# A change to a kernel

A Trainium2 kernel in raw Bass. Each change is traced through the code before it is run; then its result is given, and at the end why.

## The inputs

From the reference program:

~~~python
D_MODEL = 1024
BATCH = 1
SEQ = 1024
DEPTH = 1
MIX_WIDTH = D_MODEL
POOL_WINDOWS = (2, 4, 8, 16)
N_POOL_GROUPS = 4
POOL_WIDTH = D_MODEL // 4
POOL_GROUP = POOL_WIDTH // N_POOL_GROUPS
CONV_WIDTH = D_MODEL // 4
CONV_HEADS = 4
CONV_K = 3
HEAD_DIM = 64
N_Q_HEADS = (D_MODEL // 2) // HEAD_DIM
N_KV_HEADS = 2
GQA_GROUP = N_Q_HEADS // N_KV_HEADS
Q_WIDTH = N_Q_HEADS * HEAD_DIM
KV_WIDTH = N_KV_HEADS * HEAD_DIM
WINDOW = 128
BLOCK = 128
IN_SIZES = (POOL_WIDTH, CONV_WIDTH, CONV_WIDTH, CONV_WIDTH, Q_WIDTH, KV_WIDTH, KV_WIDTH)
IN_WIDTH = POOL_WIDTH + 3 * CONV_WIDTH + Q_WIDTH + 2 * KV_WIDTH
D_FF = 2816
EPS = 1e-6
NEG_INF = -1e30
kernel_name = "hybrid_pool_conv_swa_sink_block"
_drawn_inputs = setup_inputs
def setup_inputs(seed: int = 0) -> dict:
    key = jax.random.key(seed)
    ks = jax.random.split(key, 16)
    f32 = jnp.float32
    def nrm(k, shape, scale):
        return jax.random.normal(k, shape, f32) * scale
    def gain(k, width):
        return 1.0 + 0.1 * jax.random.normal(k, (DEPTH, width), f32)
    return {
        "x": nrm(ks[0], (BATCH, SEQ, D_MODEL), 1.0),
        "norm_mix_pre": gain(ks[1], D_MODEL),
        "w_in": nrm(ks[2], (DEPTH, D_MODEL, IN_WIDTH), D_MODEL ** -0.5),
        "pool_w": nrm(ks[3], (DEPTH, N_POOL_GROUPS, POOL_GROUP, POOL_GROUP), POOL_GROUP ** -0.5),
        "pool_scale": gain(ks[4], POOL_WIDTH),
        "conv_w": nrm(ks[5], (DEPTH, CONV_K, CONV_WIDTH), CONV_K ** -0.5),
        "attn_sinks": nrm(ks[6], (DEPTH, N_Q_HEADS), 0.5),
        "w_o": nrm(ks[7], (DEPTH, MIX_WIDTH, D_MODEL), MIX_WIDTH ** -0.5),
        "norm_mix_post": gain(ks[8], D_MODEL),
        "norm_ffn_pre": gain(ks[9], D_MODEL),
        "ffn_w_up": nrm(ks[10], (DEPTH, D_MODEL, 2 * D_FF), D_MODEL ** -0.5),
        "ffn_conv_w": nrm(ks[11], (DEPTH, CONV_K, 2 * D_FF), CONV_K ** -0.5),
        "ffn_conv_b": nrm(ks[12], (DEPTH, 2 * D_FF), 0.02),
        "ffn_w_down": nrm(ks[13], (DEPTH, D_FF, D_MODEL), D_FF ** -0.5),
        "norm_ffn_post": gain(ks[14], D_MODEL),
    }
def setup_inputs(seed=0):
    import zlib
    import numpy as np
    out = dict(_drawn_inputs(seed))
    spreads = {}
    factors = {'attn_sinks': 8.0, 'ffn_conv_b': 3.532}
    for name, (base, spread) in spreads.items():
        noise = np.random.default_rng([zlib.crc32(name.encode()), seed]).standard_normal(out[name].shape)
        drawn = base * np.exp(spread * noise) if base else spread * noise
        out[name] = __import__('jax').numpy.asarray(drawn.astype(out[name].dtype))
    for name, factor in factors.items():
        out[name] = (out[name] * factor).astype(out[name].dtype)
    return out
~~~

## The kernel

This version passes the check below. Parts that the changes do not touch are left out, as marked.

~~~python
from contextlib import ExitStack
import concourse.bass as bass
import numpy as np
from concourse import mybir
F32 = mybir.dt.float32
F32R = mybir.dt.float32r
U32 = mybir.dt.uint32
ALU = mybir.AluOpType
ACT = mybir.ActivationFunctionType
AX = mybir.AxisListType
P = 128
SEQ = 1024
DM = 1024
KD = DM // P
NT = SEQ // P
HALF = 512
# ... lines 17 to 19 left out
NF = DFF // P
HD = 64
NH = 8
EPS = 1e-6
# ... lines 24 to 39 left out
PLAIN = 3
SEVEN = NF - PLAIN
HK = NF // 2
DOWN_PRODUCTS = ((1, 0, True), (2, 0, False), (7, 4, True), (5, 0, True), (6, 0, False),
                 (3, 0, False), (4, 4, False))
STEPS = 7 * HK
# ... lines 46 to 51 left out
def build(nc, consts, x, norm_mix_pre, w_in, pool_w, pool_scale, conv_w, attn_sinks, w_o,
          norm_mix_post, norm_ffn_pre, ffn_w_up, ffn_conv_w, ffn_conv_b, ffn_w_down,
          norm_ffn_post, out):
    x2_dram = nc.dram_tensor("x2_dram", (SEQ, DM), F32, kind="Internal").ap()
    act_dram = nc.dram_tensor("act_dram", (DFF, SEQ), F32, kind="Internal").ap()
    r_dram = {i: nc.dram_tensor(f"r{i}_dram", (HK * P, HALF), F32, kind="Internal").ap()
              for i in (4, 5, 6, 7)}
    s_dram = {i: nc.dram_tensor(f"s{i}_dram", (HK * P, HALF), F32, kind="Internal").ap()
              for i in (1, 2, 3, 4)}
    w_down = ffn_w_down[0]
    w_down_blocks = {(d, k): w_down[k * HK * P:(k + 1) * HK * P, d * HALF:(d + 1) * HALF]
                     for d in range(2) for k in range(2)}
    x_d, out_d = x[0], out[0]
# ... lines 65 to 68 left out
    with ctx:
        def alloc(stack, name, shape, dt=F32):
            return stack.enter_context(nc.sbuf_tensor(name, shape, dt))
        def sem(name):
            return ctx.enter_context(nc.semaphore(name))
# ... lines 74 to 78 left out
        sumsq = alloc(ctx, "sumsq", [P, 32])
        meansq = alloc(ctx, "meansq", [P, 32])
        rstd = alloc(ctx, "rstd", [P, 32])
        half_sums = alloc(ctx, "half_sums", [P, 8])
# ... lines 83 to 85 left out
        wraw = alloc(ctx, "wraw", [P, RAW, DM])
        whi = alloc(ctx, "whi", [P, SPLIT, DM], F32R)
        wlo = alloc(ctx, "wlo", [P, SPLIT, DM], F32R)
        gain_a = alloc(ctx, "gain_a", [P, DM])
        h1 = ExitStack()
        k_hi = alloc(h1, "k_hi", [P, 2, SEQ], F32R)
        k_lo = alloc(h1, "k_lo", [P, 2, SEQ], F32R)
        mix_pc = alloc(h1, "mix_pc", [P, NT, 4, P])
        q_parts = alloc(h1, "q_parts", [P, NT, NH, P], F32R)
        h1.close()
        h1b = ExitStack()
        alloc(h1b, "under_mix_att", [P, NT * KD * P])
        mix_att = alloc(h1b, "mix_att", [P, NT, 2, 4, P])
        h1b.close()
        h2 = ExitStack()
        h2hi = alloc(h2, "h2hi", [P, NT, KD, P], F32R)
        h2lo = alloc(h2, "h2lo", [P, NT, KD, P], F32R)
        h2.close()
# ... lines 104 to 111 stand in the diff
        hhi = alloc(x1, "hhi", [P, NT, KD, P], F32R)
        hlo = alloc(x1, "hlo", [P, NT, KD, P], F32R)
        wo_hi = hhi[:].rearrange("p t k c -> p t (k c)")
        wo_lo = hlo[:].rearrange("p t k c -> p t (k c)")
        xa = ExitStack()
        xin = alloc(xa, "xin", [P, 3, DM])
        hrow_a = alloc(xa, "hrow_a", [P, 2, DM])
        xa.close()
        xb_ = ExitStack()
        s_sb = alloc(xb_, "s_sb", [P, 2, 4, P])
        prob = alloc(xb_, "prob", [P, 2, 4, P])
        pt_cur = alloc(xb_, "pt_cur", [P, 4, P])
        pt_prev = alloc(xb_, "pt_prev", [P, 4, P])
        pool_u = alloc(xb_, "pool_u", [P, PAD + SEQ])
        sum_a = alloc(xb_, "sum_a", [P, PAD + SEQ])
        sum_b = alloc(xb_, "sum_b", [P, PAD + SEQ])
# ... lines 128 to 139 left out
        gain_b = alloc(xc, "gain_b", [P, DM])
        mhi = alloc(xc, "mhi", [P, 2, KD, P], F32R)
        mlo = alloc(xc, "mlo", [P, 2, KD, P], F32R)
        xres = alloc(xc, "xres", [P, DM])
        x2b = alloc(xc, "x2b", [P, 2, DM])
        hrow_c = alloc(xc, "hrow_c", [P, DM])
        xc.close()
        x1.close()
        x2_ = ExitStack()
        r_hi = [alloc(x2_, f"r_hi{i}", [P, 4, 4, P], F32R) for i in range(4)]
        r_lo = [alloc(x2_, f"r_lo{i}", [P, 4, 4, P], F32R) for i in range(4)]
        w2hi = alloc(x2_, "w2hi", [P, 2, DM], F32R)
        w2lo = alloc(x2_, "w2lo", [P, 2, DM], F32R)
        w_sums = alloc(x2_, "w_sums", [P, 4, HALF])
        yg = alloc(x2_, "yg", [P, 2, SEQ])
        yv = alloc(x2_, "yv", [P, 2, SEQ])
        x2_.close()
        x2a = ExitStack()
        alloc(x2a, "under_r_made", [P, 4 * 4 * HALF])
        r_full = [alloc(x2a, f"r_full{i}", [P, 4, HALF]) for i in range(4)]
        x2a.close()
# ... lines 161 to 166 stand in the diff
        ps = ctx.enter_context(nc.psum_tensor("ps", [P, 8, HALF], F32))
        def banks(b, n=2):
            return ps[:, b:b + n, :].rearrange("p b c -> p (b c)")
        ident = cst[:, 0:P]
        free_gt = cst[:, P:2 * P]
        cur_ok = cst[:, 2 * P:3 * P]
        prev_ok = cst[:, 3 * P:4 * P]
        inv_cnt = cst[:, 4 * P:4 * P + 2 * PAD].rearrange("p (i c) -> p i c", i=2)
        inv_w = cst[:, 4 * P + 2 * PAD:4 * P + 2 * PAD + 2]
        def pool_sc(i):
            return par_a[:, 4 * NF + i:4 * NF + i + 1]
        def conv_tap(j, c):
            at = 4 * NF + 2 + 2 * j + c
            return par_a[:, at:at + 1]
        def ffn_tap(j, f):
            return par_b[:, bass.ds(f, 1)] if j == 2 else par_a[:, bass.ds(2 * NF * j + f, 1)]
        def ffn_bias(f):
            return par_b[:, bass.ds(2 * NF + f, 1)]
        consts_in = sem("consts_in")
        params_in = sem("params_in")
        pool_w_in = sem("pool_w_in")
        gain_in = sem("gain_pre_in")
        gains_mix_in = sem("gains_mix_in")
        gain_out_in = sem("gain_out_in")
        xin_in = [sem(f"xin_in{i}") for i in range(3)]
        xres_in = sem("xres_in")
        landed = [sem(f"w_landed{i}") for i in range(RAW)]
        x2_saved = [sem("x2_saved0"), sem("x2_saved1")]
        act_saved = [sem("act_saved0"), sem("act_saved1")]
        act_added = [sem("act_added0"), sem("act_added1")]
        sum_saved = sem("act_sums_saved")
        sum_added = sem("act_sums_added")
# ... lines 199 to 205 stand in the diff
        set_ = sem("small_consts_set")
# ... lines 207 to 213 stand in the diff
        turned = sem("hrow_transposed")
        ht_rounded = sem("ht_rounded")
        ht_split = sem("ht_split")
        proj_done = sem("proj_done")
        k_rounded = sem("k_rounded")
        q_rounded = sem("q_rounded")
        k_ready = sem("k_ready")
        q_ready = sem("q_ready")
        v_ready = sem("v_chan_ready")
        vt_ready = sem("v_tok_ready")
        scored = sem("scores_done")
        s_copied = sem("scores_copied")
        s_masked = sem("scores_masked")
        negmax = sem("negmax_ready")
        expd = sem("exp_done")
# ... lines 229 to 256 left out
        seven_done = sem("seven_products_done")
# ... lines 258 to 268 left out
        bank_done = sem("down_banks_done")
        part_copied = sem("down_products_copied")
        part_added = sem("down_products_added")
        final = sem("out_tile_ready")
# ... lines 273 to 286 left out
        def saved(p):
            return 16 * sum(2 if i < HK else 1 for i in range(p % 2, p + 1, 2))
        def added(p):
            return 32 * len(range(HK + (HK + p) % 2, p + 1, 2))
        def buffer_saved(engine, p):
            engine.wait_ge(act_saved[p % 2], saved(p))
            if p >= HK:
                engine.wait_ge(act_added[p % 2], added(p))
        def sum_saved_of(engine, p):
            if p < HK:
                engine.wait_ge(sum_saved, 48 * (p + 1))
            else:
                engine.wait_ge(sum_added, 16 * (p + 1 - HK))
# ... lines 300 to 323 left out
        def _(sp):
# ... lines 325 to 342 left out
            def load_step(s):
                i, k = divmod(s, HK)
                if s < RAW:
                    sp.wait_ge(u_split, 4 * (SEVEN - 2 + s // 2) + 4)
                else:
                    sp.wait_ge(d_split, s - RAW + 1)
                if s == 0:
                    for p in (HK - 2, HK - 1):
                        sp.wait_ge(act_saved[p % 2], saved(p))
                if s == HK:
                    for p in (NF - 2, NF - 1):
                        sp.wait_ge(act_saved[p % 2], saved(p))
                if s == 2 * HK:
                    for p in (NF - 2, NF - 1):
                        sp.wait_ge(act_added[p % 2], added(p))
                    sp.wait_ge(sum_saved, 48 * HK)
                    sp.wait_ge(sum_added, 16 * HK)
                    sp.wait_ge(w_summed, 16 * 4)
                near, far = slice(k * P, (k + 1) * P), slice((HK + k) * P, (HK + k + 1) * P)
# ... lines 362 to 374 left out
                    n = UP0 + 2 * p + val
                    if p - 2 < PLAIN:
                        sp.wait_ge(w_split, n - RAW + 1)
                    else:
                        sp.wait_ge(u_split, 4 * (p - 2 - PLAIN) + 4)
                    sp.dma_start(wraw[:, n % RAW, :].rearrange("p (k c) -> p k c", k=KD),
                                 w_up_v[:, :, p * P + val * DFF:(p + 1) * P + val * DFF])\
                      .then_inc(landed[n % RAW], 16)
            def save_act(p):
                sp.wait_ge(act_ready, p + 1)
                rows, j = slice(p * P, (p + 1) * P), p % 2
                if p < HK:
                    sp.dma_start(act_dram[rows, 0:HALF], yv[:, j, 0:HALF]).then_inc(act_saved[j], 16)
                    sp.dma_start(r_dram[7][rows, :], yv[:, j, HALF:]).then_inc(act_saved[j], 16)
                    sp.wait_ge(sum_ready, p + 1)
                    for i in (5, 6, 4):
# ... lines 391 to 396 stand in the diff
                sp.dma_start(xin[:, t % 3, :], x_d[t * P:(t + 1) * P, :])\
                  .then_inc(xin_in[t % 3], 16)
            load_x(0)
            load_x(1)
            sp.dma_start(gain_a[:, :], norm_mix_pre.broadcast_to([P, DM])).then_inc(gain_in, 16)
            sp.dma_start(cst[:, :], consts).then_inc(consts_in, 16)
            load_in(0)
            load_in(1)
            load_x(2)
            for t in range(3, NT):
                load_x(t)
            for n in range(2, RAW):
                load_in(n)
            taps = ffn_conv_w[0].rearrange("j (f p) -> (j f) p", p=P)
            sp.dma_start(par_rows[0:4 * NF, 0, :], taps[0:4 * NF, :]).then_inc(params_in, 16)
            sp.dma_start(par_rows[4 * NF:4 * NF + 2, 0, :],
# ... lines 413 to 423 left out
            sp.dma_start(gain_a[:, :], norm_mix_post.broadcast_to([P, DM]))\
# ... lines 425 to 432 left out
            sp.dma_start(gain_b[:, :], norm_ffn_pre.broadcast_to([P, DM]))\
# ... lines 434 to 437 left out
            for t in range(NT):
                sp.wait_ge(x2_ready, t + 1)
                sp.dma_start(x2_dram[t * P:(t + 1) * P, :], x2b[:, t % 2, :])\
                  .then_inc(x2_saved[t % 2], 16)
                if t < NT - 1:
                    sp.dma_start(xres[:, :], x_d[(t + 1) * P:(t + 2) * P, :])\
                      .then_inc(xres_in, 16)
            sp.wait_ge(hrow_ready, 2 * NT)
            sp.dma_start(gain_a[:, :], norm_ffn_post.broadcast_to([P, DM]))\
              .then_inc(gain_out_in, 16)
            for p in range(2, NF):
                load_pair(p)
                if p >= 3:
                    save_act(p - 3)
            for s in range(RAW):
                load_step(s)
            save_act(NF - 3)
            save_act(NF - 2)
            for s in range(RAW, 2 * RAW):
                load_step(s)
# ... lines 458 to 479 stand in the diff
        @block.gpsimd
        def _(pool):
            pool.memset(power[:, :], -0.5).then_inc(set_, 1)
            pool.memset(neg_big[:, :], NEG).then_inc(set_, 1)
            pool.memset(pool_mat[:, :, :], 0.0).then_inc(set_, 1)
            def root(i, seen):
                pool.wait_ge(squared, seen)
                pool.tensor_scalar(meansq[:, i:i + 1], sumsq[:, i:i + 1], 1.0 / DM, EPS,
                                   ALU.mult, ALU.add).then_inc(ms_ready, 1)
                pool.wait_ge(ms_ready, seen)
                pool.tensor_tensor(rstd[:, i:i + 1], meansq[:, i:i + 1], power[:, :], ALU.pow)\
                    .then_inc(rstd_ready, 1)
            for i in range(NT):
                root(i, i + 1)
            pool.wait_ge(set_, 3)
# ... lines 495 to 504 left out
            pool.dma_start(s_dram[1][:, :], w_down_blocks[1, 1], accum_op=ALU.add)\
                .then_inc(w_summed, 16)
            pool.dma_start(s_dram[3][:, :], w_down_blocks[1, 0], accum_op=ALU.add)\
                .then_inc(w_summed, 16)
            pool.wait_ge(w_summed, 32)
            pool.dma_start(s_dram[2][:, :], s_dram[1][:, :], accum_op=ALU.add,
# ... lines 511 to 513 left out
            def whole_quarter(i, out):
                hi, lo = (block_of(h, i).rearrange("p t k c -> p t (k c)") for h in (h2hi, h2lo))
                pool.tensor_tensor(r_full[out][:, :, :], hi, lo, ALU.add).then_inc(quartered, 1)
            def sum_weights(q):
# ... lines 518 to 524 left out
                pool.tensor_tensor(w_sums[:, 0:2, :], raw[:, 0:4:3, :],
                                   raw[:, 2:3, :].broadcast_to([P, 2, HALF]), ALU.add)\
                    .then_inc(summed, 1)
                pool.wait_ge(summed, 3 * q + 1)
                pool.tensor_tensor(w_sums[:, 2, :], w_sums[:, 1, :], raw[:, 0, :], ALU.add)\
                    .then_inc(summed, 1)
                pool.wait_ge(summed, 3 * q + 2)
                pool.tensor_tensor(w_sums[:, 3, :], w_sums[:, 2, :], raw[:, 1, :], ALU.add)\
# ... lines 533 to 538 left out
            pool.dma_start(s_dram[4][:, :], s_dram[2][:, :], accum_op=ALU.add,
                           max_dma_last_dim=4 * HALF).then_inc(w_summed, 16)
            def add_act(p):
                k, j = p - HK, p % 2
                rows = slice(k * P, (k + 1) * P)
                pool.wait_ge(act_ready, p + 1)
                pool.wait_ge(act_saved[k % 2], saved(k))
                pool.wait_ge(sum_saved, 48 * (k + 1))
                for i in (7, 6):
                    pool.dma_start(r_dram[i][rows, :], yv[:, j, HALF:], accum_op=ALU.add)\
                        .then_inc(act_added[j], 16)
                pool.wait_ge(sum_ready, p + 1)
                pool.dma_start(r_dram[4][rows, :], act_sum, accum_op=ALU.add).then_inc(sum_added, 16)
            for q in range(SEVEN):
                sum_weights(q)
                if PLAIN + q - 2 >= HK:
                    add_act(PLAIN + q - 2)
            add_act(NF - 2)
# ... lines 557 to 571 stand in the diff
        @block.scalar
        def _(act):
            def round_weight(base, q, hi, slot):
                n = base + RAW * q
                act.wait_ge(landed[base % RAW], 16 * (base // RAW + 1 + q))
                act.activation(hi[:, slot, :], wraw[:, base % RAW, :], ACT.Copy)\
                   .then_inc(w_rounded, 1)
            def round_ring(n):
                r = n if n < W_O0 else n - KD
                if r >= SPLIT:
                    act.wait_ge(proj_done, use_of[r - SPLIT] + 1 + (r - SPLIT == NIN - 1))
                round_weight(n, 0, whi, r % SPLIT)
            def square_x(t):
                act.wait_ge(xin_in[t % 3], 16 * (t // 3 + 1))
                if t >= 2:
                    act.wait_ge(turned, t - 1)
                act.activation(hrow_a[:, t % 2, :], xin[:, t % 3, :], ACT.Square,
                               accum_out=sumsq[:, t:t + 1]).then_inc(squared, 1)
# ... lines 590 to 611 left out
            src = take(0)
            for kv in range(2):
                for e in range(2):
                    last = act.activation(k_hi[e * HD:(e + 1) * HD, kv, :],
                                          src[kv * HD:(kv + 1) * HD, :], ACT.Copy)
# ... lines 617 to 619 left out
            def round_q(j):
                src = take(use_of[2 + j])
                for e in range(2):
                    act.activation(q_parts[0:HD, :, 2 * j + e, :],
                                   src[e * HD:(e + 1) * HD, :]
# ... lines 625 to 634 left out
            def exps(u):
# ... lines 636 to 638 left out
                for i in range(4):
                    act.activation(prob[:, u % 2, i, :], s_sb[:, u % 2, i, :], ACT.Exp,
                                   bias=small[:, u % 2, 1, i:i + 1], scale=QK_SCALE,
                                   accum_out=small[:, u % 2, 3, i:i + 1])
                act.activation(small[:, u % 2, 4, :], small[:, u % 2, 2, :], ACT.Exp)\
                   .then_inc(expd, 1)
            def copy_attended(u):
                act.wait_ge(pv_done, u + 1)
                b, kv = UNIT[u]
                act.activation(mix_att[:, b, kv, 0:2, :].rearrange("p k c -> p (k c)"),
                               ps[:, 7, 0:2 * P], ACT.Copy).then_inc(pv_out, 1)
            def copy_pooled(i):
                act.wait_ge(pool_mixed, i + 1)
                act.activation(mix_pc[:, :, i, :], banks(4).rearrange("p (t c) -> p t c", t=NT),
                               ACT.Copy, scale=pool_sc(i)).then_inc(pool_out, 1)
# ... lines 654 to 668 left out
            def start_conv(c):
                act.wait_ge(conv_v, c + 1)
                act.activation(gate_y[:, :], conv_in[:, :], ACT.Copy,
                               scale=conv_tap(2, c)).then_inc(conv_y, 1)
# ... lines 673 to 717 left out
            for t in range(NT):
                src = wo_bank(t)
# ... lines 720 to 722 left out
                act.activation(x2b[:, t % 2, :], banks(src), ACT.Square,
                               accum_out=sumsq[:, NT + 2 * t:NT + 2 * t + 1]).then_inc(squared, 1)
# ... lines 725 to 729 left out
                act.activation(hrow_c[:, :], x2b[:, t % 2, :], ACT.Square,
                               accum_out=sumsq[:, NT + 2 * t + 1:NT + 2 * t + 2])\
                   .then_inc(squared, 1)
# ... lines 733 to 735 left out
            def plain_step(p):
# ... lines 737 to 742 left out
                act.activation(yg[:, j, :], banks(4 * j), ACT.Identity, bias=ffn_bias(p),
                               scale=ffn_tap(2, p)).then_inc(yg_started, 1)
# ... lines 745 to 750 left out
                act.activation(yv[:, j, :], banks(4 * j + 2), ACT.Identity,
                               bias=ffn_bias(p + NF), scale=ffn_tap(2, p + NF))\
                   .then_inc(yv_started, 1)
                start_silu(p)
            def start_silu(p):
                act.wait_ge(up_freed, 2 * p + 1)
                act.activation(yg[:, p % 2, :], yg[:, p % 2, :], ACT.Silu).then_inc(silu_done, 1)
# ... lines 758 to 762 left out
            def round_entry(q, i):
                pair = PLAIN + q
                before = 4 * q + i - RING
                if before >= 0:
                    act.wait_ge(seven_done, 7 * (before // 4) + ENTRY_LAST[before % 4])
                elif (4 * q + i) % RING >= 2:
                    act.wait_ge(up_done, 2 * PLAIN)
                if i in (0, 3):
# ... lines 771 to 773 left out
                    src = raw[:, 0:2, :] if i == 0 else raw[:, 3:4, :]
                else:
                    act.wait_ge(summed, 3 * q + (1 if i == 1 else 3))
                    src = w_sums[:, 0:2, :] if i == 1 else w_sums[:, 2:4, :]
                out = entry(q, i, False)
                act.activation(out[:, 0:1, :] if i == 3 else out, src, ACT.Copy)\
                   .then_inc(u_rounded, 1)
            def keep(q, which):
                pair = PLAIN + q
                g0, g1, v0, v1 = pair_banks(pair)
                act.wait_ge(seven_done, 7 * q + which + 1)
# ... lines 785 to 789 left out
                out = (yg[:, pair % 2, 0:HALF], yg[:, pair % 2, HALF:], yv[:, pair % 2, 0:HALF])[which]
                act.activation(out, ps[:, (v0, g1, v0)[which], :], ACT.Copy).then_inc(kept, 1)
            def start_gate(q):
                pair = PLAIN + q
                act.wait_ge(seven_done, 7 * q + 6)
                act.wait_ge(folded, 3 * q + 3)
                act.activation(yg[:, pair % 2, :], banks(4 * (pair % 2)), ACT.Identity,
                               bias=ffn_bias(pair), scale=ffn_tap(2, pair)).then_inc(yg_started, 1)
            def start_value(q):
                pair = PLAIN + q
                act.wait_ge(seven_done, 7 * q + 7)
                act.wait_ge(folded, 3 * q + 3)
                act.activation(yv[:, pair % 2, :], banks(4 * (pair % 2) + 2), ACT.Identity,
                               bias=neg_bias[:, pair:pair + 1], scale=ffn_tap(2, pair + NF))\
                   .then_inc(yv_started, 1)
            def round_step(s):
                i = s // HK
                before = s - DOWN_RING
                if s < 2:
                    act.wait_ge(seven_done, 7 * (SEVEN - 2) + 6 + s)
                elif s < 4:
                    act.wait_ge(seven_done, 7 * (SEVEN - 1) + 2 + s)
                elif s < DOWN_RING:
                    act.wait_ge(seven_done, 7 * SEVEN)
                elif before % HK >= HK - LEAD:
                    act.wait_ge(bank_done, 4 * (before // HK + 1))
                else:
                    act.wait_ge(step_done, (HK - LEAD) * (before // HK) + before % HK + 1)
                act.wait_ge(down_landed[step_raw(s)], 32 * (s // RAW + 1))
                hi, raw = step_place(s, False), wraw[:, step_raw(s), :]
                if i == NEGATED:
                    act.activation(hi[:, 0:HALF], raw[:, 0:HALF], ACT.Copy, scale=-1.0)
                    act.activation(hi[:, HALF:], raw[:, HALF:], ACT.Copy).then_inc(d_rounded, 1)
                else:
                    act.activation(hi, raw, ACT.Copy).then_inc(d_rounded, 1)
            def copy_product(i, t):
# ... lines 826 to 835 stand in the diff
            plain_step(0)
            plain_step(1)
            round_difference(0)
            round_entry(0, 0)
            round_entry(0, 1)
            round_difference(1)
            plain_step(2)
            round_difference(2)
            round_entry(0, 2)
            round_entry(0, 3)
            round_difference(3)
            for q in range(SEVEN):
                if q >= 1:
                    start_value(q - 1)
                    start_silu(PLAIN + q - 1)
                if q + 1 < SEVEN:
# ... lines 852 to 854 left out
                if q + 1 < SEVEN:
                    for i in range(1, 4):
                        round_entry(q + 1, i)
                else:
                    for s in range(4):
                        round_step(s)
                start_gate(q)
            start_value(SEVEN - 1)
            start_silu(NF - 1)
            for s in range(4, STEPS):
                i, k = divmod(s, HK)
                if k == LEAD and i - 1 in (0, 1, 3):
                    for t in range(4):
                        copy_product(i - 1, t)
                if i == 6 and LEAD <= k < LEAD + 4:
                    t = k - LEAD
                    act.wait_ge(part_added, 12 + t + 1)
# ... lines 872 to 881 stand in the diff
            def finish_step(instruction):
                instruction.then_inc(dve_step, 1)
                steps[0] = steps[0] + 1
                dve.wait_ge(dve_step, steps[0])
            def low_weight(base, q, hi, lo, slot):
                n = base + RAW * q
                dve.wait_ge(w_rounded, n + 1)
                dve.tensor_tensor(lo[:, slot, :], wraw[:, base % RAW, :], hi[:, slot, :],
                                  ALU.subtract).then_inc(w_split, 1)
            def low_ring(n):
                r = n if n < W_O0 else n - KD
                low_weight(n, 0, whi, wlo, r % SPLIT)
            def norm_x(t):
                if t == 0:
                    dve.wait_ge(gain_in, 16)
                dve.wait_ge(rstd_ready, t + 1)
                dve.scalar_tensor_tensor(hrow_a[:, t % 2, :], xin[:, t % 3, :], rstd[:, t:t + 1],
                                         gain_a[:, :], ALU.mult, ALU.mult)\
# ... lines 900 to 924 left out
            src = take(0)
            for kv in range(2):
                dve.wait_ge(k_rounded, kv + 1)
                for e in range(2):
                    rows = slice(e * HD, (e + 1) * HD)
                    last = dve.tensor_tensor(k_lo[rows, kv, :], src[kv * HD:(kv + 1) * HD, :],
# ... lines 931 to 933 left out
            dve.tensor_scalar(neg_sinks[:, :], sinks[:, :], -1.0, None, ALU.mult)\
               .then_inc(par_ok, 1)
            dve.wait_ge(par_turned, 1)
            dve.tensor_copy(par_a[:, :], ps[:, 6, 0:4 * NF + 8]).then_inc(par_ok, 1)
            dve.tensor_copy(par_b[:, :], ps[:, 7, 0:4 * NF]).then_inc(par_ok, 1)
            dve.wait_ge(par_ok, 3)
            dve.tensor_scalar(neg_bias[:, :], par_b[:, 3 * NF:4 * NF], -1.0, None, ALU.mult)\
# ... lines 941 to 943 left out
            def low_q(j):
                src = take(use_of[2 + j])
                for e in range(2):
                    dve.wait_ge(q_rounded, 2 * j + e + 1)
                    last = dve.tensor_tensor(q_parts[HD:P, :, 2 * j + e, :],
                                             src[e * HD:(e + 1) * HD, :]
# ... lines 950 to 966 left out
            def mask_scores(u):
# ... lines 968 to 974 left out
                finish_step(dve.reduce_max(small[:, u % 2, 0, :], s, AX.X))
                finish_step(dve.scalar_tensor_tensor(quad(u, 1), quad(u, 0), -QK_SCALE,
                                                   sink_view[1][:, kv], ALU.mult, ALU.min))
                dve.tensor_tensor(quad(u, 2), quad(u, 1), sink_view[0][:, kv], ALU.add)\
                   .then_inc(negmax, 1)
            def norm_probs(u):
                dve.wait_ge(expd, u + 1)
                finish_step(dve.tensor_tensor(small[:, u % 2, 5, :], small[:, u % 2, 3, :],
                                            small[:, u % 2, 4, :], ALU.add))
                finish_step(dve.reciprocal(small[:, u % 2, 0, :], small[:, u % 2, 5, :]))
                p = prob[:, u % 2, :, :]
                dve.tensor_tensor(p, p, over_keys(small[:, u % 2, 0, :]), ALU.mult)\
                   .then_inc(p_norm, 1)
            def mask_probs(u):
# ... lines 989 to 991 left out
                turned_p = ps[:, 6, :].rearrange("p (h q) -> p h q", h=4)
                last = dve.tensor_tensor(pt_cur[:, :, :], turned_p, over_heads(cur_ok), ALU.mult)
                if UNIT[u][0]:
                    last = dve.tensor_tensor(pt_prev[:, :, :], turned_p, over_heads(prev_ok),
                                             ALU.mult)
                last.then_inc(p_masked, 1)
            def trailing_sum(dst, src, by, rows=slice(0, P)):
                finish_step(dve.tensor_tensor(dst[rows, PAD:], src[rows, PAD:],
                                            src[rows, PAD - by:PAD + SEQ - by], ALU.add))
# ... lines 1001 to 1012 left out
            def pool_means(i):
                halves = ((sum_a, slice(0, HD)), (sum_b, slice(HD, P)))
                for total, rows in halves:
                    ins = dve.scalar_tensor_tensor(
                        pool_d[rows, i, PAD:], total[rows, 2 * PAD:], inv_w[rows, i:i + 1],
                        pool_u[rows, 2 * PAD:], ALU.mult, ALU.subtract)
                for total, rows in halves:
                    ins = dve.tensor_tensor(pool_d[rows, i, 0:PAD], total[rows, PAD:2 * PAD],
                                            inv_cnt[rows, i, :], ALU.mult)
                finish_step(ins)
                dve.tensor_tensor(pool_d[:, i, 0:PAD], pool_d[:, i, 0:PAD],
                                  pool_u[:, PAD:2 * PAD], ALU.subtract).then_inc(pool_ready, 1)
            def conv_step(s):
                c = (s - 2) // 3
                if s % 3 == 0:
                    dve.wait_ge(gate_in, c + 1)
                    dve.tensor_tensor(conv_in[:, :], take(7 + s), gate_y[:, :], ALU.mult)\
# ... lines 1030 to 1032 left out
            def gate_conv(c, src, tiles):
                as_tiles = "p (t c) -> p t c"
                dve.tensor_tensor(mix_pc[:, tiles, 2 + c, :],
                                  src.rearrange(as_tiles, t=NT)[:, tiles, :],
                                  gate_y[:, :].rearrange(as_tiles, t=NT)[:, tiles, :], ALU.mult)\
                   .then_inc(mix_conv, 1)
            def conv_taps(c):
                dve.wait_ge(conv_y, c + 1)
                for j, by in ((1, 1), (0, 2)):
                    finish_step(dve.scalar_tensor_tensor(
                        gate_y[:, by:], conv_in[:, :SEQ - by], conv_tap(j, c), gate_y[:, by:],
                        ALU.mult, ALU.add))
# ... lines 1045 to 1100 left out
            for t in range(NT):
# ... lines 1102 to 1104 left out
                dve.scalar_tensor_tensor(rows, banks(wo_bank(t)), rstd[:, i:i + 1], gain_a[:, :],
                                         ALU.mult, ALU.mult).then_inc(wo_norm, 1)
                dve.wait_ge(wo_norm, t + 1)
                dve.wait_ge(xres_in, 16 * (t + 1))
                dve.tensor_tensor(rows, rows, xres[:, :], ALU.add).then_inc(x2_ready, 1)
# ... lines 1110 to 1114 left out
                dve.scalar_tensor_tensor(hrow_c[:, :], rows, rstd[:, i + 1:i + 2], gain_b[:, :],
                                         ALU.mult, ALU.mult).then_inc(hrow_ready, 1)
# ... lines 1117 to 1119 left out
            def add_taps(y, src, f):
                finish_step(dve.scalar_tensor_tensor(y[:, 1:], src[:, :SEQ - 1], ffn_tap(1, f),
                                                   y[:, 1:], ALU.mult, ALU.add))
                dve.scalar_tensor_tensor(y[:, 2:], src[:, :SEQ - 2], ffn_tap(0, f), y[:, 2:],
                                         ALU.mult, ALU.add).then_inc(up_freed, 1)
            def low_step(s):
                dve.wait_ge(d_rounded, s + 1)
                hi, lo, raw = step_place(s, False), step_place(s, True), wraw[:, step_raw(s), :]
                if s // HK == NEGATED:
                    dve.scalar_tensor_tensor(lo[:, 0:HALF], raw[:, 0:HALF], -1.0, hi[:, 0:HALF],
                                             ALU.mult, ALU.subtract)
# ... lines 1131 to 1134 left out
            def gate_taps(p):
                dve.wait_ge(yg_started, p + 1)
                add_taps(yg[:, p % 2, :], banks(4 * (p % 2)), p)
# ... lines 1138 to 1140 left out
            def gate_value(p, sign):
                dve.wait_ge(up_freed, 2 * p + 2)
                dve.wait_ge(silu_done, p + 1)
                y, g = yv[:, p % 2, :], yg[:, p % 2, :]
                near, far = slice(0, HALF), slice(HALF, SEQ)
                if p < HK:
                    dve.scalar_tensor_tensor(y[:, near], y[:, near], sign, g[:, near],
                                             ALU.mult, ALU.mult)
                    dve.scalar_tensor_tensor(y[:, far], y[:, far], -sign, g[:, far],
                                             ALU.mult, ALU.mult).then_inc(act_ready, 1)
                else:
                    dve.scalar_tensor_tensor(y, y, sign, g, ALU.mult, ALU.mult)\
# ... lines 1153 to 1156 left out
                dve.tensor_tensor(act_sum, y[:, far], y[:, near],
                                  ALU.add if p < HK else ALU.subtract).then_inc(sum_ready, 1)
# ... lines 1159 to 1173 left out
            def low_entry(q, i):
# ... lines 1175 to 1177 left out
                if i == 0:
                    src = raw[:, 0:2, :]
                elif i == 3:
                    src, hi, lo = raw[:, 3:4, :], hi[:, 0:1, :], lo[:, 0:1, :]
                else:
                    dve.wait_ge(summed, 3 * q + 3)
                    src = w_sums[:, 2 * i - 2:2 * i, :]
                dve.tensor_tensor(lo, src, hi, ALU.subtract).then_inc(u_split, 1)
            def fold(q, which):
                pair = PLAIN + q
                g0, g1, v0, v1 = pair_banks(pair)
                dve.wait_ge(seven_done, 7 * q + 4 + which)
                dve.wait_ge(kept, 3 * q + 1 + which)
                part = (yg[:, pair % 2, 0:HALF], yg[:, pair % 2, HALF:], yv[:, pair % 2, 0:HALF])[which]
                dve.tensor_tensor(ps[:, (g0, v1, g1)[which], :], ps[:, (g0, v0, g1)[which], :], part,
                                  ALU.add).then_inc(folded, 1)
# ... lines 1194 to 1199 left out
            finish_step(dve.tensor_tensor(made(2), made(1), made(2), ALU.subtract))
            dve.scalar_tensor_tensor(made(1), made(0), -1.0, made(1), ALU.mult, ALU.subtract)\
# ... lines 1202 to 1207 left out
            dve.scalar_tensor_tensor(made(3), made(1), -1.0, made(3), ALU.mult, ALU.subtract)\
# ... lines 1209 to 1215 left out
            for q in range(SEVEN):
# ... lines 1217 to 1219 left out
                if q + 1 < SEVEN:
# ... lines 1221 to 1237 left out
            def add_product(i, t):
                left, right = ffb[:, t, 0:HALF], ffb[:, t, HALF:]
                dve.wait_ge(bank_done, 4 * i + t + 1)
                if i == 2:
                    dve.wait_ge(part_copied, t + 1)
                    dve.tensor_tensor(right, ps[:, 4 + t, :], left, ALU.add).then_inc(part_added, 1)
                elif i == 4:
                    dve.wait_ge(part_added, 4 + 2 * t)
                    dve.scalar_tensor_tensor(right, ps[:, t, :], -1.0, right, ALU.mult, ALU.subtract)\
                       .then_inc(part_added, 1)
                    dve.wait_ge(part_added, 4 + 2 * t + 1)
                    dve.wait_ge(part_copied, 8 + t + 1)
                    dve.scalar_tensor_tensor(ps[:, 4 + t, :], right, -1.0, ffa[:, t, HALF:],
                                             ALU.mult, ALU.subtract).then_inc(part_added, 1)
                else:
# ... lines 1253 to 1263 stand in the diff
                if k == LEAD and i - 1 in (2, 4, 5):
                    for t in range(4):
                        add_product(i - 1, t)
# ... lines 1267 to 1285 stand in the diff
        def _(pe):
            def product(acc, w_hi, w_lo, x_hi, x_lo, first, last, looped=False):
                pe.matmul(acc, w_hi, x_hi, start=first, stop=False, skip_group_check=looped)
                pe.matmul(acc, w_hi, x_lo, start=False, stop=False, skip_group_check=looped)
                return pe.matmul(acc, w_lo, x_hi, start=False, stop=last,
                                 skip_group_check=looped)
            def turn(i, rows):
                pe.wait_ge(hrow_ready, i + 1)
                b, _ = turn_banks(i)
                for k in range(KD):
                    last = pe.transpose(ps[:, b + k // 4, (k % 4) * P:(k % 4 + 1) * P],
                                        rows[:, k * P:(k + 1) * P], ident)
                last.then_inc(turned, 1)
            def turn_x(t):
                if t >= 2:
                    pe.wait_ge(ht_split, t - 1)
                turn(t, hrow_a[:, t % 2, :])
            def channels(acc_bank, slot, hi, lo, tiles, ks=range(KD)):
                acc = ps[:, acc_bank, :].rearrange("p (t c) -> p t c", t=4)
# ... lines 1305 to 1314 left out
            def keep_clock(n):
                for _ in range(n):
                    pe.matmul(ps[:, 0, 0:2 * P], pool_mat[:, 0, :], pool_mat[:, :, :],
# ... lines 1318 to 1337 left out
            pe.transpose(ps[:, 6, 0:4 * NF + 8], par_rows[0:4 * NF + 8, 0, :],
                         ident[0:4 * NF + 8, 0:4 * NF + 8])
            pe.transpose(ps[:, 7, 0:4 * NF], par_rows[0:4 * NF, 1, :],
# ... lines 1341 to 1351 left out
            for b in range(NT):
                last = pe.transpose(ps[:, 2 + b // 4, (b % 4) * P:(b % 4 + 1) * P],
# ... lines 1354 to 1357 left out
            def score(u):
# ... lines 1359 to 1370 left out
                for e in range(2):
                    for g in range(2):
                        at = g * 2 * P + (first - b + 1) * P
                        acc = ps[:, 4 + e, at:(g + 1) * 2 * P]
# ... lines 1375 to 1378 left out
            def turn_probs(u):
# ... lines 1380 to 1382 left out
                for i in range(4):
                    last = pe.transpose(ps[:, 6, i * P:(i + 1) * P], prob[:, u % 2, i, :], ident)
                last.then_inc(p_turned, 1)
            def attend(u):
# ... lines 1387 to 1392 left out
                cols = slice(kv * HD, (kv + 1) * HD)
                for e in range(2):
                    acc = ps[e * HD:(e + 1) * HD, 7, 0:2 * P]
                    heads = slice(2 * e, 2 * e + 2)
                    last = pe.matmul(acc, v_tok[:, b, cols],
                                     pt_cur[:, heads, :].rearrange("p h q -> p (h q)"),
                                     start=True, stop=b == 0)
                    if b:
                        last = pe.matmul(acc, v_tok[:, b - 1, cols],
# ... lines 1402 to 1404 left out
            def pool_product(i):
# ... lines 1406 to 1409 left out
                for c in range(2):
                    last = pe.matmul(ps[:, 4 + c, :], pool_mat[:, i, :],
# ... lines 1412 to 1434 left out
            def out_project(t):
# ... lines 1436 to 1442 left out
                for k in range(KD):
                    if t == 0:
                        pe.wait_ge(w_split, W_O0 + k + 1)
                    for c in range(2):
                        cols = slice(c * HALF, (c + 1) * HALF)
                        last = product(ps[:, wo_bank(t) + c, :], mhi[:, t % 2, k, :],
                                       mlo[:, t % 2, k, :], wo_hi[:, k, cols], wo_lo[:, k, cols],
# ... lines 1450 to 1483 left out
            def seventh(q, s, i, half, hi, lo, bank, fresh):
                pe.wait_ge(u_split, 4 * q + i + 1)
                w_hi, w_lo = entry(q, i, False), entry(q, i, True)
                acc = ps[:, bank, :].rearrange("p (t c) -> p t c", t=4)
# ... lines 1488 to 1491 left out
                last.then_inc(seven_done, 1)
            for q in range(SEVEN):
# ... lines 1494 to 1523 left out
            for i, (_, bank, fresh) in enumerate(DOWN_PRODUCTS):
                at_end = LEAD if i < 6 else TAIL
                groups = [range(LEAD)] + [range(k, k + 1) for k in range(LEAD, HK - at_end)]
                groups.append(range(HK - at_end, HK))
                for ks in groups:
                    for t in range(4):
# ... lines 1530 to 1532 left out
                        for k in ks:
                            s = HK * i + k
# ... lines 1535 to 1537 left out
                            last = product(ps[:, bank + t, :], hi[:, tok], lo[:, tok], hi[:, HALF:],
                                           lo[:, HALF:], fresh and k == 0, k == HK - 1, True)
                        if ks[-1] == HK - 1:
                            last.then_inc(bank_done, 1)
                    if ks[-1] < HK - 1:
# ... lines 1543 to 1557 left out
def kernel(**inputs):
# ... lines 1559 to 1565 left out
    out = nc.dram_tensor("out_0", (1, SEQ, DM), F32, kind="ExternalOutput").ap()
# ... lines 1567 to 1569 left out
~~~

## The check

Each version is built for the chip and then run in the instruction-level simulator with its race detector on. The run must end, and the outputs must be finite and agree with the reference within bounds. A version can fail by a data race, a semaphore race, a deadlock, NaN or inf, wrong values, a read of memory that it has not written, or a refusal by the build. The simulator fills memory that was never written with NaN and refuses most reads of bytes that still belong to an earlier tile. The race detector takes semaphore waits and drains, with what follows from them, as order. Queue order serves between TensorE's matmuls and transposes, except in the row-tile case below; on another engine it does not order a compute instruction's write after an earlier compute instruction's read, whatever the distance. It also counts as data races, when nothing orders them, two engines on one PSUM bank and 32-partition quadrant, reads included; two matmuls from different row tiles of one tiling mode into one bank and quadrant; and two Pool instructions in which different Q7 cores both read or both write the same 16 partitions, the cores being counted from each operand's start partition. A wait on an engine's compute instruction covers its earlier compute instructions. Most reads of SBUF or PSUM bytes last written under another tensor's name are refused, padding included.

## Change 1, to the kernel above

~~~diff
--- before.py
+++ after.py
@@ -104,8 +104,6 @@
         h3 = ExitStack()
         ffa = alloc(h3, "ffa", [P, 4, DM])
         ffb = alloc(h3, "ffb", [P, 4, DM])
-        ob = alloc(h3, "ob", [P, 4, DM])
-        x2f = alloc(h3, "x2f", [P, 4, DM])
         h3.close()
         alloc(ctx, "region_h", [P, 2 * NT * KD * P])
         x1 = ExitStack()
@@ -161,6 +159,7 @@
         x3_ = ExitStack()
         dhi = alloc(x3_, "dhi", [P, 2, DM], F32R)
         dlo = alloc(x3_, "dlo", [P, 2, DM], F32R)
+        x2f = alloc(x3_, "x2f", [P, NT, DM])
         x3_.close()
         act_sum = cst[:, 0:HALF]
         v_chan = pool_d[:, 1, :]
@@ -199,7 +198,7 @@
         w_copied = sem("down_weight_blocks_copied")
         w_summed = sem("down_weight_blocks_added")
         down_landed = [sem(f"down_landed{i}") for i in range(RAW)]
-        x2_in = [sem(f"x2_in{i}") for i in range(4)]
+        x2_in = [sem(f"x2_in{i}") for i in range(NT)]
         out_saved = [sem(f"out_saved{i}") for i in range(4)]
         w_rounded = sem("w_rounded")
         w_split = sem("w_split")
@@ -207,7 +206,7 @@
         par_turned = sem("params_transposed")
         par_ok = sem("params_ready")
         squared = sem("squares_summed")
-        halves_added = sem("half_sums_added")
+        halves_ready = sem("half_means_ready")
         ms_ready = sem("meansq_ready")
         rstd_ready = sem("rstd_ready")
         hrow_ready = sem("hrow_ready")
@@ -391,6 +390,9 @@
                         sp.dma_start(r_dram[i][rows, :], act_sum).then_inc(sum_saved, 16)
                 else:
                     sp.dma_start(act_dram[rows, :], yv[:, j, :]).then_inc(act_saved[j], 16)
+            def load_x2(i):
+                t = (i + 4) % NT
+                sp.dma_start(x2f[:, t, :], x2_dram[t * P:(t + 1) * P, :]).then_inc(x2_in[t], 16)
             def load_x(t):
                 if t >= 3:
                     sp.wait_ge(hrow_ready, t - 2)
@@ -458,22 +460,20 @@
             save_act(NF - 1)
             for s in range(2 * RAW, STEPS):
                 load_step(s)
-                if s == 3 * HK:
-                    sp.wait_ge(bank_done, 4)
+                if s == 2 * HK:
+                    sp.wait_ge(seven_done, 7 * SEVEN)
                     for q in x2_saved:
                         sp.wait_ge(q, 16 * NT // 2)
-                    for t in range(4):
-                        sp.dma_start(x2f[:, t, :], x2_dram[(4 + t) * P:(5 + t) * P, :])\
-                          .then_inc(x2_in[t], 16)
+                if s >= 2 * HK and s % 4 == 0 and (s - 2 * HK) // 4 < NT:
+                    load_x2((s - 2 * HK) // 4)
             for t in range(4):
                 sp.wait_ge(final, t + 1)
-                sp.dma_start(out_d[(4 + t) * P:(5 + t) * P, :], ob[:, t, :]).then_inc(out_saved[t], 16)
-                sp.dma_start(x2f[:, t, :], x2_dram[t * P:(t + 1) * P, :]).then_inc(x2_in[t], 16)
+                sp.dma_start(out_d[(4 + t) * P:(5 + t) * P, :], ffb[:, t, :]).then_inc(out_saved[t], 16)
             for t in range(4):
                 for c in range(2):
                     cols = slice(c * HALF, (c + 1) * HALF)
                     sp.wait_ge(final, 4 + 2 * t + c + 1)
-                    sp.dma_start(out_d[t * P:(t + 1) * P, cols], ob[:, t, cols])\
+                    sp.dma_start(out_d[t * P:(t + 1) * P, cols], ffa[:, t, cols])\
                       .then_inc(out_saved[t], 16)
             for q in out_saved:
                 sp.wait_ge(q, 48)
@@ -557,15 +557,12 @@
             add_act(NF - 1)
             for t in range(4):
                 root(3 * NT + t, 3 * NT + 1 + t)
+            pool.wait_ge(halves_ready, 1)
             for t in range(4):
                 i = 3 * NT + 4 + t
                 pool.wait_ge(squared, 3 * NT + 8 + t + 1)
-                pool.tensor_tensor(sumsq[:, i:i + 1], half_sums[:, 2 * t:2 * t + 1],
-                                   half_sums[:, 2 * t + 1:2 * t + 2], ALU.add)\
-                    .then_inc(halves_added, 1)
-                pool.wait_ge(halves_added, t + 1)
-                pool.tensor_scalar(meansq[:, i:i + 1], sumsq[:, i:i + 1], 1.0 / DM, EPS,
-                                   ALU.mult, ALU.add).then_inc(ms_ready, 1)
+                pool.tensor_tensor(meansq[:, i:i + 1], half_sums[:, 4 + t:4 + t + 1],
+                                   half_sums[:, t:t + 1], ALU.add).then_inc(ms_ready, 1)
                 pool.wait_ge(ms_ready, i + 1)
                 pool.tensor_tensor(rstd[:, i:i + 1], meansq[:, i:i + 1], power[:, :], ALU.pow)\
                     .then_inc(rstd_ready, 1)
@@ -826,10 +823,11 @@
                 out = {0: ffb[:, t, 0:HALF], 1: ffa[:, t, 0:HALF], 3: ffa[:, t, HALF:]}[i]
                 act.wait_ge(bank_done, 4 * i + t + 1)
                 act.activation(out, ps[:, t, :], ACT.Copy).then_inc(part_copied, 1)
-            def square(src, total, seen):
+            def square(src, total, seen, scale=1.0):
                 if seen > 0:
                     act.wait_ge(squared, 3 * NT + seen)
-                act.activation(src[1], src[0], ACT.Square, accum_out=total).then_inc(squared, 1)
+                act.activation(src[1], src[0], ACT.Square, scale=scale, accum_out=total)\
+                   .then_inc(squared, 1)
             for q in x2_saved:
                 act.wait_ge(q, 16 * NT // 2)
             act.wait_ge(neg_ready, 1)
@@ -872,10 +870,12 @@
                     square((ffb[:, t, :], yg[:, 0, :]), sumsq[:, 3 * NT + t:3 * NT + t + 1], t)
                 round_step(s)
             for t in range(4):
-                square((ffa[:, t, 0:HALF], yg[:, 0, 0:HALF]), half_sums[:, 2 * t:2 * t + 1], 4 + t)
+                square((ffa[:, t, 0:HALF], yg[:, 0, 0:HALF]), half_sums[:, t:t + 1], 4 + t,
+                       DM ** -0.5)
             for t in range(4):
                 act.wait_ge(bank_done, 24 + t + 1)
-                square((ps[:, 4 + t, :], yg[:, 0, 0:HALF]), half_sums[:, 2 * t + 1:2 * t + 2], 8 + t)
+                square((ps[:, 4 + t, :], yg[:, 0, 0:HALF]), half_sums[:, 4 + t:4 + t + 1], 8 + t,
+                       DM ** -0.5)
         @block.vector
         def _(dve):
             steps = [0]
@@ -1253,11 +1253,12 @@
                     dve.tensor_tensor(left, ps[:, t, :], left, ALU.add).then_inc(part_added, 1)
             def finish_tile(t):
                 dve.wait_ge(rstd_ready, 3 * NT + t + 1)
-                finish_step(dve.scalar_tensor_tensor(ob[:, t, :], ffb[:, t, :],
+                finish_step(dve.scalar_tensor_tensor(ffb[:, t, :], ffb[:, t, :],
                                                    rstd[:, 3 * NT + t:3 * NT + t + 1],
                                                    gain_a[:, :], ALU.mult, ALU.mult))
-                dve.wait_ge(x2_in[t], 16)
-                dve.tensor_tensor(ob[:, t, :], ob[:, t, :], x2f[:, t, :], ALU.add).then_inc(final, 1)
+                dve.wait_ge(x2_in[4 + t], 16)
+                dve.tensor_tensor(ffb[:, t, :], ffb[:, t, :], x2f[:, 4 + t, :], ALU.add)\
+                   .then_inc(final, 1)
             dve.wait_ge(gain_out_in, 16)
             for s in range(4, STEPS):
                 i, k = divmod(s, HK)
@@ -1267,19 +1268,21 @@
                 low_step(s)
                 if i == 6 and LEAD + 2 <= k < LEAD + 6:
                     finish_tile(k - LEAD - 2)
+            dve.wait_ge(squared, 3 * NT + 8)
             for t in range(4):
-                dve.wait_ge(out_saved[t], 16)
-                dve.tensor_tensor(ob[:, t, 0:HALF], ffa[:, t, 0:HALF], gain_a[:, 0:HALF], ALU.mult)
+                dve.tensor_tensor(ffa[:, t, 0:HALF], ffa[:, t, 0:HALF], gain_a[:, 0:HALF], ALU.mult)
+            dve.tensor_scalar(half_sums[:, 0:4], half_sums[:, 0:4], EPS, None, ALU.add)\
+               .then_inc(halves_ready, 1)
             for t in range(4):
                 i = 3 * NT + 4 + t
                 dve.wait_ge(squared, 3 * NT + 8 + t + 1)
-                finish_step(dve.scalar_tensor_tensor(ob[:, t, HALF:], ps[:, 4 + t, :], -1.0,
+                finish_step(dve.scalar_tensor_tensor(ffa[:, t, HALF:], ps[:, 4 + t, :], -1.0,
                                                    gain_a[:, HALF:], ALU.mult, ALU.mult))
                 dve.wait_ge(rstd_ready, i + 1)
-                dve.wait_ge(x2_in[t], 32)
+                dve.wait_ge(x2_in[t], 16)
                 for c in range(2):
                     cols = slice(c * HALF, (c + 1) * HALF)
-                    dve.scalar_tensor_tensor(ob[:, t, cols], ob[:, t, cols],
+                    dve.scalar_tensor_tensor(ffa[:, t, cols], ffa[:, t, cols],
                                              rstd[:, i:i + 1], x2f[:, t, cols],
                                              ALU.mult, ALU.add).then_inc(final, 1)
         @block.tensor
~~~

### Trace

1. Hunks in order.
 - Allocation: `ob` and the four-slot `x2f` leave `h3`. A new `x2f` of `[P, NT, DM]` follows `dhi` and `dlo` in `x3_`.
 - Semaphores: `x2_in` grows from 4 to 8, and `halves_added` becomes `halves_ready`.
 - SP: new `load_x2`, with loads spread over steps after `2 * HK`. Output DMAs read `ffb` and `ffa`. The reload of `x2f` and the wait `bank_done, 4` are gone.
 - Pool: waits on `halves_ready`, then one add straight into `meansq`.
 - ACT: `square` takes a scale, and `half_sums` columns are regrouped as t and 4+t.
 - DVE: tiles finish in place in `ffb` and `ffa`, with a new EPS add on `half_sums[:, 0:4]`. The `out_saved[t]` wait goes.

2. Where does `x2f` now lie? `x3_` opens at the base shared with `x1` and `x2_`. `dhi` and `dlo` take 8 KiB each, so `x2f` covers 16 to 48 KiB of that region. In `x2_`, each `r_hi[i]` is 4*4*128*4 = 8 KiB, so `r_hi` fills 0 to 32, `r_lo` 32 to 64, `w2hi` and `w2lo` 64 to 80, `w_sums` 80 to 88, `yg` 88 to 96 and `yv` 96 to 104. `x2f` therefore lies on `r_hi[2..3]` and `r_lo[0..1]`, and also on `r_full[0..1]`, which begin at 32 KiB. It misses `yg`, the squares' scratch, and `w2hi`. The 48 KiB total is below the 104 of `x2_`, so space does not grow. `region_h` still spans 64 KiB over `ffa` and `ffb`.

3. Can a load of `x2f` overwrite `r_hi` or `r_lo` while PE still reads them? SP executes `sp.wait_ge(seven_done, 7 * SEVEN)` at s = 22 before any `load_x2`. PE increments `seven_done` seven times per q, so this value belongs to the last product, and a wait on it covers the earlier TensorE reads. The difference writers precede those products; their exact waits in `seventh` are left out. The older overlays of this range, `hhi` and `hlo`, were consumed in `out_project`, long before. The body of `step_place` is left out, but the printed `round_step` also waits for `7 * SEVEN` before slots from 4 up, matching `dhi` over `r_hi[0]`. `dhi` and `dlo` keep their offsets.

4. Does the loop reach every load? NF = 22, HK = 11 and STEPS = 77. The printed `load_step` waits give two pairs in four slots, so RAW = 4 and the loop starts at 8; s = 22 is met. The condition `s % 4 == 0` fails at 22, so the first load is at s = 24: (24-22)//4 = 0. Then 28 gives 6//4 = 1, 40 gives 18//4 = 4, 52 gives 30//4 = 7, and 56 gives 8 and is excluded. All i from 0 to 7 appear once, as t = 4, 5, 6, 7, 0, 1, 2, 3. The s = 22 waits come first.

5. Is the loaded `x2_dram` complete? The wait is 16*8//2 = 64 on both `x2_saved`, and each of the two gets four DMAs, so 64 is the full count. Could the SP waits stall the pipeline? `load_step(22)` already needs `d_split` of 19, which lies beyond the seven products, so the added waits are met by then.

6. Semaphore values on `x2_in[t]`: one DMA each, 16. DVE waits `x2_in[4 + t], 16` and `x2_in[t], 16`. No earlier increment can stand in. `out_saved[t]` gets one DMA of tile 4+t and two half-tiles, 48 in all, and only the final 48 is awaited. That agrees with the Trainium skill's DMA page, where only the full increment means all data has landed.

7. `finish_tile(t)` now writes `ffb[:, t, :]` over its own input. Who else reads it? ACT squares `ffb[:, t, :]`. DVE first waits `rstd_ready, 3 * NT + t + 1`, which Pool raises after `root(3 * NT + t, 3 * NT + 1 + t)` has waited on that square. The chain ACT to Pool to DVE orders the overwrite after the read. `finish_step` separates the product from the add. SP sends `ffb` only after `final` reaches t+1, and nothing writes `ffb` afterwards, so dropping the `out_saved` wait costs nothing.

8. Tail, left half of `ffa`. ACT reads `ffa[:, t, 0:HALF]` in the squares numbered 3*NT+5 to 3*NT+8. DVE overwrites it in place. Is there an order? The added `dve.wait_ge(squared, 3 * NT + 8)` stands before all four multiplies, so all four reads are finished. ACT's copy of product 1 precedes those squares, with `square` itself waiting on `squared`.

9. Tail, right half. `ffa[:, t, HALF:]` was read by DVE in `add_product(4, t)`; queue order alone does not order a later DVE write. The later `finish_step` calls in `finish_tile` wait on DVE's own completion and cover that read. ACT's write in `copy_product(3, t)` was ordered before it by `part_copied, 8 + t + 1`. For the final scale, `finish_step` after the PSUM product covers both that product and the earlier left-half multiply, so c = 0 and c = 1 read settled bytes.

10. PSUM at the tail: ACT squares bank 4+t after `bank_done, 24 + t + 1`. DVE reads bank 4+t after `squared, 3 * NT + 8 + t + 1`, while ACT may be on bank 5+t. The PSUM page forbids two engines on one bank and quadrant; these are separate banks, and PE has finished each one.

11. The half means. The scale DM**-0.5 is 1/32, exact, so Square yields x²/1024 and the accumulator gives each half's share of the mean. Columns 0 to 3 hold the left halves and 4 to 7 the right. `tensor_scalar(half_sums[:, 0:4], ..., EPS, None, ALU.add)` adds EPS once. Pool adds columns 4+t and t, the required mean plus EPS; the sign of PSUM does not matter under the square. All operands of Pool are in SBUF.

12. Races on `half_sums`: ACT may write column 4+t while DVE updates columns 0 to 3, but those are different bytes. Pool waits `halves_ready, 1` for DVE's columns and `squared, 3 * NT + 8 + t + 1` for ACT's. The removed `halves_added` guarded a Pool intermediate in `sumsq` that no longer exists. The power still waits `ms_ready, i + 1`; i runs 28 to 31, inside 32 columns. Consecutive Pool operands start at partition 0, so each Q7 core keeps its own 16 partitions.

13. Is there a cycle through `halves_ready`? DVE reaches it after `finish_tile(3)`, which needs `rstd_ready` 28; Pool issues the four roots before its new wait. ACT's first four half squares need no signal from DVE's tail. DVE's final `rstd_ready, i + 1` needs Pool, which needs ACT's bank squares, which need only PE. SP finishes all `x2f` loads by s = 52, before the output waits. The graph has no cycle.

14. Forecast: no printed line leaves an access unordered or a value wrong. The riskiest new access is the load of `x2f` onto old `r_hi` and `r_lo`, closed by `sp.wait_ge(seven_done, 7 * SEVEN)`. Next is the in-place `ffa` multiply, closed by `dve.wait_ge(squared, 3 * NT + 8)`. The version should pass; the remaining doubt is in the unprinted `step_place` and `seventh` lines.

Verdict before the run: it passes the check (chance of passing: 90 in 100).

### Result

The version passed the check.

## Why change 1 passed

A near version failed with a data race:

~~~text
RaceCondition: Single-core race (core 0)
READ(ffa) without proper synchronization with prior op WRITE(ffa) which is DVE instruction #678, but this READ is only synchronized with DVE instructions through #677.
Prior Instruction I-3787 : DVE TensorScalarPtr wait:S[squares_summed]>=33 out=[dt.float32@ffa_set+512:[[4096, 128], [1, 512]]] in=[dt.float32@ps_set+2048:[[4096, 128], [1, 512]], -1, dt.float32@gain_a_set+512:[[1024, 128], [1, 512]]] op0=AluOpType.mult reverse0=False op1=AluOpType.mult reverse1=False apply_transpose=False is_tensor_scalar_addr=False is_scalar_tensor_tensor=True is_tensor_tensor_scan=False negate_second_output=False 
[cut]
~~~

From that version to this one:

~~~diff
--- before.py
+++ after.py
@@ -1277,6 +1277,6 @@
                 i = 3 * NT + 4 + t
                 dve.wait_ge(squared, 3 * NT + 8 + t + 1)
-                dve.scalar_tensor_tensor(ffa[:, t, HALF:], ps[:, 4 + t, :], -1.0,
-                                         gain_a[:, HALF:], ALU.mult, ALU.mult)
+                finish_step(dve.scalar_tensor_tensor(ffa[:, t, HALF:], ps[:, 4 + t, :], -1.0,
+                                                   gain_a[:, HALF:], ALU.mult, ALU.mult))
                 dve.wait_ge(rstd_ready, i + 1)
                 dve.wait_ge(x2_in[t], 16)
~~~

The place that could most easily break is the in-place tail on `ffa`. DVE writes `ffa[:, t, HALF:]` from `ps[:, 4 + t, :]`. Soon after, DVE reads the same bytes in the `c = 1` scaling by `rstd`. The deciding rule comes from the check's text and the message: a DVE write and a later DVE read of the same bytes need a completion wait or an explicit drain between them. The Vector engine page agrees for the chip: its DRAIN does not make a same-engine read-after-write safe.

The line that keeps it right is `finish_step(dve.scalar_tensor_tensor(ffa[:, t, HALF:], ps[:, 4 + t, :], -1.0,`, which adds an increment of `dve_step` and a wait on it.

The near version had the bare instruction. Its message names the write #678, with wait `squares_summed >= 33` (3*8 + 8 + 1), `ffa` offset 512 and PSUM offset 2048, so t = 0 and bank 4. The read is covered only through #677, likely the `tensor_scalar` that raises `halves_ready`: Pool waits on that before `rstd_ready`, so DVE's wait on `rstd_ready` covers it. The product comes after it, and nothing else covers it. The reader is cut off; likely it is the `c = 1` scaling.

The left-half multiplies precede `halves_ready`, so the same chain already covers them.

The trace in hindsight. Step 9 decided it: "`finish_step` after the PSUM product covers both that product and the earlier left-half multiply" names the line the near version lacks. The recounts hold: loads at s = 24 to 52, `out_saved` 16 + 32 = 48, i from 28 to 31, and `x2f` at 16 to 48 KiB. Steps 3 and 14 leaned on the left-out `step_place` and `seventh`, and step 4 inferred RAW = 4 from the printed waits. The pass settles those doubts for the simulator's run, not for the chip. Step 14 ranked the `x2f` overlay as riskiest, while the near version's fault lay in the `ffa` tail.

To carry over. When a result is built in place by one DVE instruction and read by the next, find the completion wait or explicit drain that covers that very write; a chain through another engine covers only what DVE issued before the increment that the chain started from.
